# A change to a kernel

A Trainium2 kernel in raw Bass. Each change is traced through the code before it is run; then its result is given, and at the end why.

## The inputs

From the reference program:

~~~python
D_MODEL = 1024
BATCH = 1
SEQ = 512
DEPTH = 1
D_CONV = D_MODEL
CONV_WIDTH = 3
HEAD_DIM = 64
N_HEADS = D_MODEL // HEAD_DIM
N_KV_HEADS = N_HEADS // 8
GROUP = N_HEADS // N_KV_HEADS
WINDOW = 128
BLOCK = 128
N_BUCKETS = 32
MAX_DISTANCE = 128
D_FF = 4 * D_MODEL
EPS = 1e-6
NEG_INF = -1e30
Q_COLS = N_HEADS * HEAD_DIM
KV_COLS = N_KV_HEADS * HEAD_DIM
IN_COLS = 3 * D_CONV + Q_COLS + 2 * KV_COLS + 2 * D_MODEL
SPLITS = (D_CONV, 2 * D_CONV, 3 * D_CONV,
          3 * D_CONV + Q_COLS,
          3 * D_CONV + Q_COLS + KV_COLS,
          3 * D_CONV + Q_COLS + 2 * KV_COLS,
          3 * D_CONV + Q_COLS + 2 * KV_COLS + D_MODEL)
kernel_name = "hybrid_conv_swa_gated_block"
_drawn_inputs = setup_inputs
def setup_inputs(seed: int = 0) -> dict:
    key = jax.random.key(seed)
    ks = jax.random.split(key, 14)
    f32 = jnp.float32
    nrm = lambda k, shape, scale: jax.random.normal(k, shape, f32) * scale
    return {
        "x": nrm(ks[0], (BATCH, SEQ, D_MODEL), 1.0),
        "attn_norm_g": 1.0 + nrm(ks[1], (DEPTH, D_MODEL), 0.05),
        "w_in": nrm(ks[2], (DEPTH, D_MODEL, IN_COLS), D_MODEL ** -0.5),
        "conv_w": nrm(ks[3], (DEPTH, CONV_WIDTH, D_CONV), CONV_WIDTH ** -0.5),
        "w_conv_out": nrm(ks[4], (DEPTH, D_CONV, D_MODEL), D_CONV ** -0.5),
        "attn_sinks": nrm(ks[5], (DEPTH, N_HEADS), 0.5),
        "rel_bias": nrm(ks[6], (N_BUCKETS, N_HEADS), 0.5),
        "w_attn_out": nrm(ks[7], (DEPTH, Q_COLS, D_MODEL), Q_COLS ** -0.5),
        "w_o": nrm(ks[8], (DEPTH, D_MODEL, D_MODEL), D_MODEL ** -0.5),
        "mlp_norm_g": 1.0 + nrm(ks[9], (DEPTH, D_MODEL), 0.05),
        "w_up": nrm(ks[10], (DEPTH, D_MODEL, D_FF), D_MODEL ** -0.5),
        "w_down": nrm(ks[11], (DEPTH, D_FF, D_MODEL), D_FF ** -0.5),
        "final_norm_g": 1.0 + nrm(ks[12], (D_MODEL,), 0.05),
    }
def setup_inputs(seed=0):
    import zlib
    import numpy as np
    out = dict(_drawn_inputs(seed))
    spreads = {}
    factors = {'attn_sinks': 8.0}
    for name, (base, spread) in spreads.items():
        noise = np.random.default_rng([zlib.crc32(name.encode()), seed]).standard_normal(out[name].shape)
        drawn = base * np.exp(spread * noise) if base else spread * noise
        out[name] = __import__('jax').numpy.asarray(drawn.astype(out[name].dtype))
    for name, factor in factors.items():
        out[name] = (out[name] * factor).astype(out[name].dtype)
    return out
~~~

## The kernel

This version passes the check below. Parts that the changes do not touch are left out, as marked.

~~~python
from contextlib import ExitStack
import numpy as np
import concourse.bass as bass
from concourse import mybir
F32 = mybir.dt.float32
F32R = mybir.dt.float32r
ALU = mybir.AluOpType
ACT = mybir.ActivationFunctionType
P = 128
D = 1024
T = 512
KT = D // P
TB = T // P
HEADS, KV, HD = 16, 2, 64
# ... lines 15 to 28 left out
GC, GA, CO, AO, WO = range(5)
M1, N2, M6, M5, M7, M3, N4 = range(7)
# ... lines 31 to 60 left out
def part_no(s, i):
    return 7 * PARTED.index(s) + i
# ... lines 63 to 69 left out
def slot_of(s, i):
    n = part_no(s, i)
    return PART_SLOTS[n] if n < len(PART_SLOTS) else n % 3
def part_before(s, i):
    n, slots = part_no(s, i), [slot_of(p, k) for p in PARTED for k in range(7)]
    before = [m for m in range(n) if slots[m] == slots[n]]
# ... lines 76 to 115 left out
def build(nc, x, attn_norm_g, w_in, conv_w, w_conv_out, attn_sinks, rel_bias, w_attn_out, w_o,
          mlp_norm_g, w_up, w_down, final_norm_g, out):
    ctx = ExitStack()
    with ctx:
# ... lines 120 to 153 left out
        s_hi_tile = [place(f"s_hi_tile{i}", [P, 4, 2 * P], F32R, offset=o) for i, o in enumerate(slot_at)]
        s_lo_tile = [place(f"s_lo_tile{i}", [P, 4, 2 * P], F32R, offset=o + 2 * 4 * 4 * P) for i, o in enumerate(slot_at)]
# ... lines 156 to 199 left out
        eps = place("eps", [P, 1])
# ... lines 201 to 205 left out
        rms3 = place("rms3", [P, 3, TB])
# ... lines 207 to 216 left out
        bank = [pair[i // 2][:, i % 2, :] for i in range(8)]
# ... lines 218 to 246 left out
        mix_t, mix_ready = sem("mix_t"), sem("mix_ready")
# ... lines 248 to 259 left out
        squared, s_sum, s_hi, s_lo = sem("squared"), sem("s_sum"), sem("s_hi"), sem("s_lo")
# ... lines 261 to 274 left out
        def f32(ap):
            return ap.bitcast(F32)
# ... lines 277 to 312 left out
        def part_source(s, i):
            return {M1: a_part(s, 0, 0), N2: a_part(s, 0, 1), M6: sum_of(s, 2), M5: sum_of(s, 1),
                    M7: a_part(s, 1, 0), M3: a_part(s, 0, 1), N4: a_part(s, 1, 1)}[i]
# ... lines 316 to 321 left out
        def gate_part(i):
            if i == M6:
                return g_hi, g_lo
            if i in HS:
                slot = {M5: 0, M7: 1, M3: 2}[i]
                return s_hi_tile[slot], s_lo_tile[slot]
            a, b = {M1: (0, 0), N2: (0, 1), N4: (1, 1)}[i]
            return [four_of(h[:, part, :, :], a, b) for part in range(2)]
        def four(r):
            return pair[r][:, :, :].rearrange("p a (b n) -> p (a b) n", b=2)
# ... lines 332 to 338 left out
        def _(sp):
            def load_chunk(c, step, it, src):
# ... lines 341 to 346 left out
                dst = raw[n][:, :].rearrange("p (k n) -> p k n", k=src.shape[1])
                sp.dma_start(dst, src).then_inc(raw_in[n], 16)
# ... lines 349 to 439 left out
        def _(pool):
            g = nc.gpsimd
            g.memset(ident[:, :], 0.0).then_inc(ident_step, 1)
            g.memset(eps[:, :], EPS).then_inc(ident_step, 1)
# ... lines 444 to 493 left out
            for s in range(GA, STAGES):
                add_t3(s)
                if s == WO:
                    pool.wait_ge(s_lo, part_no(AO, M7) + 1)
# ... lines 498 to 511 left out
        def _(pe):
# ... lines 513 to 640 left out
            def residual_transposes(i, j, r):
                for k in range(4):
                    for b in range(2):
                        last = nc.tensor.transpose(four(r)[:, k, b * P:(b + 1) * P],
                                                   res[:, 2 * i + b, 512 * j + k * P:512 * j + (k + 1) * P], ident[:, :])
                last.then_inc(rt_ready, 1)
            def mixed_transposes(at_, r):
                i, j = CORNERS[at_]
                pe.wait_ge(mix_done, at_ + 1)
                pe.wait_ge(mix_ready, at_) if at_ in (1, 2) else None
                for k in range(4):
                    for b in range(2):
                        c = P * (k % 2)
                        last = nc.tensor.transpose(four(r)[:, k, b * P:(b + 1) * P],
# ... lines 655 to 667 left out
            def up_product(s, i, fresh, between=None):
                n, whi, wlo = weight_parts(s, i)
                acc = four(region(s, i))
# ... lines 671 to 691 left out
            def product(s, i, fresh, between={}):
# ... lines 693 to 695 left out
                else:
                    shi, slo = s_hi_tile[slot_of(s, i)], s_lo_tile[slot_of(s, i)]
# ... lines 698 to 702 left out
                for at_, (b, kind) in enumerate(order):
# ... lines 704 to 707 left out
                    if b == 0:
                        if kind == 0:
                            pe.wait_ge(m_hi, n + 1)
                            if s >= CO:
                                pe.wait_ge(s_hi, part_no(s, i) + 1)
                            elif i in HS:
                                pe.wait_ge(hs_in[HS.index(i)], 32)
                        elif kind == 1:
                            if s >= CO:
                                pe.wait_ge(s_lo, part_no(s, i) + 1)
# ... lines 718 to 745 left out
            for s in range(STAGES):
# ... lines 747 to 796 left out
                if s == WO:
                    pe.wait_ge(mix_ready, 3)
# ... lines 799 to 803 left out
                if s == WO:
                    pe.wait_ge(mix_ready, 4)
# ... lines 806 to 819 left out
        def _(act):
# ... lines 821 to 839 left out
            a(rms[:, 0, 0:1], eps[:, :], ACT.Sqrt)
            for b in range(TB):
# ... lines 842 to 845 left out
                a(rms[:, 0, b:b + 1], ssq[:, b:b + 1], ACT.Sqrt, bias=eps[:, :], scale=1.0 / D).then_inc(root_done, 1)
# ... lines 847 to 889 left out
                    last = a(vs[:, kb, :, 0, :], block_values(n, kb), ACT.Copy)
                last.then_inc(vs_hi, 1)
            def exponentials(n, qd):
                wait(act, shift_ready, 4 * n + (qd + 1))
                for i in range(4):
                    v = pr[:, qd % 2, i, P:2 * P]
                    a(v, v, ACT.Exp, bias=neg_m[:, qd % 2, i:i + 1], accum_out=den[:, qd % 2, i:i + 1])
                a(snk_d[:, qd % 2, :], snk_d[:, qd % 2, :], ACT.Exp).then_inc(exp_ready, 1)
            def probs_hi(n, qd):
                wait(act, pv_ready, 4 * n + qd)
                wait(act, t_ready, 4 * n + (qd + 1))
                a(pt[:, 0, 1, :], bank[B_PT][:, :], ACT.Copy).then_inc(pt_hi, 1)
            def lo_share(n, qd):
                wait(act, pv_ready, 4 * n + (qd + 1))
                a(pv_low[:, :], bank[B_PV][HD:2 * HD, :], ACT.Copy).then_inc(low_out, 1)
            def high_part(s, i):
                n, name = unit(s, i), MOVING[i]
                if name in ("T2", "T4"):
                    act.wait_ge(t_sum, 2 * s + ("T2", "T4").index(name) + 1)
                else:
                    act.wait_ge({"B11": b11_in, "B22": b22_in, "B21": b21_in, "T1": t1_in,
                                 "T3": t3_in}[name], 16 * (s + 1))
                if n == 0:
                    wait_strip(act, S_MIX + 9)
                elif n == 1:
                    act.wait_ge(lo_ready, 2 * S_OUT)
                else:
                    wait_used(act, *divmod(n - 2, 7))
                a(high[n % 2][:, :], home_raw[home_of(s, name)][:, :], ACT.Copy).then_inc(m_hi, 1)
            def mixer_block(n, it, before):
                if before is not None:
                    probs_hi(before, 2)
                stage_queries(n)
                hi_chunks(S_MIX + 1, 3, it)
                if before is not None:
                    lo_share(before, 2)
                for j in range(2):
                    act.wait_ge(half_ready[j], at(lambda v: v + 1, 5, 3, it))
                    a(ta[:, j, :], bank[j][:, :], ACT.Copy).then_inc(free_act[j], 1)
                    if j == 0 and before is not None:
                        probs_hi(before, 3)
                hi_chunks(S_MIX + 2, 3, it)
                if before is not None:
                    lo_share(before, 3)
                exponentials(n, 0)
                stage_values(n)
                exponentials(n, 1)
                if before is None:
                    act.wait_ge(hs_out, 16 * 8)
                probs_hi(n, 0)
                if it == TB - 1:
                    high_part(GC, M1)
                else:
                    hi_chunks(S_MIX + 3, 3, it)
                exponentials(n, 2)
                lo_share(n, 0)
                probs_hi(n, 1)
                if it == TB - 1:
                    high_part(GC, N2)
                lo_share(n, 1)
                exponentials(n, 3)
            mixer_block(0, 0, None)
            with act.Fori(1, TB - 1) as n:
                mixer_block(n, Pass(n, 1, TB - 1), n - 1)
            mixer_block(TB - 1, TB - 1, TB - 2)
            def gate(s, at_):
                i, j = CORNERS[at_]
                if at_ == 0 and s == GA:
                    wait_used(act, s, N2)
                    src = four(region(s, N2))
                elif at_ < 3:
                    act.wait_ge(summed, summed_no(s, at_ + 1))
                    src = (zc11, zc22, zc12)[at_]
                else:
                    wait_used(act, s, N4)
                    src = four(region(s, N4))
                if s == GC and at_ == 0:
                    act.wait_ge(logits, QUADS * TB)
                dst = four_of(mixed, i, j) if s == GC else attn_gate(at_)
                a(dst, src[:, :, :], ACT.Sigmoid).then_inc(gate_done, 1)
            def mixed_copy(at_):
                i, j = CORNERS[at_]
                act.wait_ge(mix_t, at_ + 1)
                a(four_of(mixed, i, j), four((3, 3, 3, 0)[at_])[:, :, :], ACT.Copy).then_inc(mix_ready, 1)
            def s_high(s, i):
                at_ = part_no(s, i)
                if i in (M1, N2, N4):
                    if s == CO:
                        for j in range(2):
                            act.wait_ge(free_dve[j], frees("D", j, S_OUT - 1))
                    elif s == AO:
                        act.wait_ge(pv_out, QUADS * TB)
                    elif s == WO:
                        act.wait_ge(mix_t, 4) if i == N2 else act.wait_ge(mix_ready, {M1: 2, N4: 1}[i])
                    else:
                        act.wait_ge(squared, 4 * ((s - 6) // 2) + {M1: 1, N4: 2, N2: 3}[i])
                else:
                    act.wait_ge(sums(s), sums_before(s) + {M7: 1, M6: 2, M5: 3, M3: 4}[i])
                wait_used(act, *part_before(s, i))
                src = four(0) if (s, i) == (WO, N2) else part_source(s, i)
                a(s_hi_tile[slot_of(s, i)][:, :, :], src[:, :, :], ACT.Copy).then_inc(s_hi, 1)
            def seed(s):
                if s == AO:
                    act.wait_ge(gated, 3)
                else:
                    act.wait_ge(gate_done, 4 * s)
                for b in range(2):
                    act.wait_ge(prod, 14 * s + 2 * M1 + b + 1)
                    a(pair[region(s, N2)][:, b, :], pair[region(s, M1)][:, b, :], ACT.Copy
                      ).then_inc((half_copied, copied)[b], 1)
            def copy_out(s, dst, i, scale=1.0):
                act.wait_ge(prod, 14 * s + 2 * i + 2)
                if s == GC:
                    act.wait_ge(conv1, 6 * TB)
                    for j in range(2):
                        act.wait_ge(free_dve[j], frees("D", j, S_OUT - 1))
                elif s == AO:
                    act.wait_ge(gated, {M5: 2, M6: 4}[i])
                elif s > WO and i in (M1, M6):
                    act.wait_ge(s_lo, part_no(s - 1, {M1: M6, M6: M5}[i]) + 1)
                a(dst[:, :, :], four(region(s, i))[:, :, :], ACT.Copy, scale=scale).then_inc(copied, 1)
            probs_hi(3, 2)
            copy_out(GC, zc11, M1)
            high_part(GC, M6)
            lo_share(3, 2)
            probs_hi(3, 3)
            high_part(GC, M5)
            lo_share(3, 3)
            copy_out(GC, zc12, M6, -1.0)
            high_part(GC, M7)
            gate(GC, 0)
            high_part(GC, M3)
            copy_out(GC, zc22, M5)
            high_part(GC, N4)
            high_part(GA, M1)
            gate(GC, 1)
            high_part(GA, N2)
            gate(GC, 2)
            gate(GC, 3)
            seed(GA)
            high_part(GA, M6)
            high_part(GA, M5)
            copy_out(GA, zc12, M6, -1.0)
            gate(GA, 0)
            s_high(CO, M1)
            high_part(GA, M7)
            s_high(CO, N2)
            high_part(GA, M3)
            copy_out(GA, zc22, M5)
            s_high(CO, M6)
            high_part(GA, N4)
            s_high(CO, M5)
            gate(GA, 1)
            high_part(CO, M1)
            s_high(CO, M7)
            gate(GA, 2)
            high_part(CO, N2)
            gate(GA, 3)
            seed(CO)
            high_part(CO, M6)
            s_high(CO, M3)
            high_part(CO, M5)
            copy_out(CO, zc12, M6, -1.0)
            s_high(CO, N4)
            high_part(CO, M7)
            s_high(AO, M1)
            high_part(CO, M3)
            copy_out(CO, zc22, M5)
            s_high(AO, N2)
            high_part(CO, N4)
            s_high(AO, M6)
            high_part(AO, M1)
            high_part(AO, N2)
            seed(AO)
            high_part(AO, M6)
            s_high(AO, M5)
            high_part(AO, M5)
            s_high(AO, M7)
            copy_out(AO, zc12, M6, -1.0)
            high_part(AO, M7)
            s_high(AO, M3)
            s_high(AO, N4)
            high_part(AO, M3)
            copy_out(AO, zc22, M5)
            mixed_copy(0)
            high_part(AO, N4)
            high_part(WO, M1)
            mixed_copy(1)
            s_high(WO, M1)
# ... lines 1079 to 1086 stand in the diff
                    a(dst[:, k, :], four(r)[:, k, :], ACT.Copy,
                      scale=pcol[:, g2 + 4 * j + k:g2 + 4 * j + k + 1]).then_inc(h2_raw, 1)
            def h2_high(i):
                src = {M1: h2_a11, N2: h2_a12, N4: h2_a22}.get(i, h2_sum[i])
                if i in (M1, N2, N4):
                    act.wait_ge(h2_raw, {M1: 4, N2: 12, N4: 8}[i])
                else:
                    act.wait_ge(h2_sums, {M7: 1, M6: 2, M5: 3, M3: 4}[i])
                if i in (M5, M3):
                    act.wait_ge(h2_ready, {M5: M1, M3: N2}[i] + 1)
                a(h2_hi[i][:, :, :], src[:, :, :], ACT.Copy).then_inc(h2_split, 1)
            def square_part(n, b, ch, ready):
                act.wait_ge(drained, ready)
                wait(act, ss2_ready, n)
                a(ty[:, 0, :], res[:, b, 512 * ch:512 * ch + 512], ACT.Square,
                  accum_out=ss2[:, ch, b:b + 1]).then_inc(ss2_ready, 1)
            def square(s, at_):
                src, i, j = ((zc11, 0, 0), (zc22, 1, 1), (zc12, 0, 1), (zc11, 1, 0))[at_]
                act.wait_ge(relu_done, 4 * ((s - 5) // 2) + at_ + 1)
                if at_ == 0:
                    act.wait_ge(s_lo, part_no(s - 1, N4) + 1)
                a(a_part(s, i, j), src[:, :, :], ACT.Square).then_inc(squared, 1)
            def sum_squares(b, ch, part):
                a(tz[:, 0, 0:512], res[:, b, 512 * ch:512 * ch + 512], ACT.Square,
                  accum_out=ss3[:, part, b:b + 1]).then_inc(ss3_ready, 1)
            def early_squares(b):
# ... lines 1113 to 1120 stand in the diff
            high_part(WO, M7)
            raw_corner(0, h2_a11, 0, 0)
            h2_high(M1)
            square_part(0, 0, 0, 2)
            square_part(1, 1, 0, 2)
            high_part(WO, M3)
            s_high(WO, M3)
            high_part(WO, N4)
            s_high(WO, N4)
            square_part(2, 2, 1, 5)
            square_part(3, 3, 1, 5)
            high_part(WO + 1, M1)
            raw_corner(1, h2_a22, 1, 0)
            raw_corner(2, h2_a12, 1, 3)
            h2_high(N2)
            for s in range(WO + 1, STAGES, 2):
                first = s == WO + 1
                high_part(s, N2)
                if first:
                    square_part(4, 0, 1, 6)
                    square_part(5, 1, 1, 6)
                    raw_corner(3, h2_a21, 0, 2)
                high_part(s, M6)
                if first:
                    h2_high(M6)
                copy_out(s, zc11, M1)
                if first:
                    square_part(6, 2, 0, 7)
                    square_part(7, 3, 0, 8)
                    h2_high(M5)
                high_part(s, M5)
                if first:
                    act.wait_ge(rr2_step, 1)
                    a(rr2[:, 0, :], ss2[:, 2, :], ACT.Sqrt, bias=eps[:, :], scale=1.0 / D).then_inc(rr2_step, 1)
                if first:
                    h2_high(M7)
                else:
                    square(s, 0)
                high_part(s, M7)
                copy_out(s, zc12, M6, -1.0)
                if first:
                    act.wait_ge(rrow_t, 1)
                    a(rrow[:, :], bank[7], ACT.Copy).then_inc(rrow_ready, 1)
                    h2_high(M3)
                    h2_high(N4)
                    square(s, 0)
                s_high(s + 1, M1)
                high_part(s, M3)
                copy_out(s, zc22, M5)
                high_part(s, N4)
                square(s, 1)
                high_part(s + 1, M1)
                square(s, 2)
                s_high(s + 1, N2)
                high_part(s + 1, N2)
                square(s, 3)
                high_part(s + 1, M6)
                s_high(s + 1, M6)
                high_part(s + 1, M5)
                s_high(s + 1, M5)
                high_part(s + 1, M7)
                s_high(s + 1, M7)
                high_part(s + 1, M3)
                s_high(s + 1, M3)
                if s + 2 >= STAGES:
                    act.wait_ge(s_lo, part_no(STAGES - 1, M5) + 1)
                    for b in range(2):
                        early_squares(b)
                high_part(s + 1, N4)
                s_high(s + 1, N4)
                if s + 2 < STAGES:
                    high_part(s + 2, M1)
            for b in range(2, TB):
                early_squares(b)
            act.wait_ge(ss3_ready, TB)
            a(rms3[:, 0, :], ss3[:, 0, :], ACT.Identity, bias=eps[:, :], scale=1.0 / D).then_inc(root3_part, 1)
            act.wait_ge(root3_part, 1)
            def root_of(b):
                act.wait_ge(drained, drained_before(STAGES - 1) + 6 + b)
                act.wait_ge(ss3_ready, TB + b)
                sum_squares(b, 1 - early(b), 1)
                act.wait_ge(ss3_ready, TB + b + 1)
                a(rms3[:, 1, b:b + 1], ss3[:, 1, b:b + 1], ACT.Sqrt, bias=rms3[:, 0, b:b + 1],
                  scale=1.0 / D).then_inc(root3_done, 1)
            def scale_early(b):
# ... lines 1206 to 1211 left out
                a(res[:, b, 512 * ch:512 * ch + 512], res[:, b, 512 * ch:512 * ch + 512], ACT.Copy,
                  scale=rms3[:, 2, b:b + 1]).then_inc(out_early[b], 1)
# ... lines 1214 to 1223 left out
        def _(dve):
# ... lines 1225 to 1232 left out
            for b in range(TB):
# ... lines 1234 to 1236 left out
                dst, src = (xn[:, b, :], xn[:, b, :]) if b < TB - 1 else (diag[:, :], ident[:, :])
                v.tensor_scalar(dst, src, rms[:, 1, b:b + 1], None, ALU.mult).then_inc(xn_ready, 1)
# ... lines 1239 to 1256 left out
            for kg in range(KV):
                src = slice(HD * kg, HD * kg + HD)
                dve.wait_ge(k_hi, 2 * kg + 2)
                for up in range(2):
                    i = v.scalar_tensor_tensor(out=klo[HD * up:HD * up + HD, kg, :], in0=bank[1][src, :],
                                               scalar=SCALE, in1=f32(khi[src, kg, :]), op0=ALU.mult,
# ... lines 1263 to 1376 left out
            def conv_gate(n, it, j):
                dve.wait_ge(half_ready[j], at(lambda w: w + 1, 7, 3, it))
                wait(dve, conv1, n * 6 + (3 * j + 3))
                v.tensor_tensor(y[:, cols(n * 2 + j, 1), :], bank[j][:, :].rearrange("p (a n) -> p a n", a=1),
                                ty[:, j:j + 1, :], ALU.mult).then_inc(free_dve[j], 1)
            def sum_t2(s):
                if s == WO:
                    dve.wait_ge(s_lo, part_no(AO, N4) + 1)
                elif s:
                    wait_used(dve, s - 1, M6)
                dve.wait_ge(b11_in, 16 * (s + 1))
                dve.wait_ge(t3_in, 16 * (s + 1))
                t2, b11, t3 = (home_raw[home_of(s, n)][:, :] for n in ("T2", "B11", "T3"))
                v.tensor_tensor(t2, b11, t3, ALU.add).then_inc(t_sum, 1)
            def sum_t4(s):
                if s == GC:
                    wait_strip(dve, S_OUT - 1)
                elif s == GA:
                    wait_used(dve, GC, M1)
                elif s < WO:
                    wait_used(dve, s - 1, N4)
                elif s == WO:
                    wait_used(dve, AO, M7)
                elif s > WO + 1:
                    wait_used(dve, s - 2, N4)
                dve.wait_ge(b21_in, 16 * (s + 1))
                dve.wait_ge(t_sum, 2 * s + 1)
                t4, b21, t2 = (home_raw[home_of(s, n)][:, :] for n in ("T4", "B21", "T2"))
                v.tensor_tensor(t4, b21, t2, ALU.add).then_inc(t_sum, 1)
            def low_part(s, i):
                n, home = unit(s, i), home_of(s, MOVING[i])
                dve.wait_ge(m_hi, n + 1)
                v.tensor_tensor(home_lo[home][:, :], home_raw[home][:, :], f32(high[n % 2][:, :]),
                                ALU.subtract).then_inc(m_lo, 1)
            def mixer_block(n, it, before):
                first = before is None
                if not first:
                    probs_lo(before, 2)
                    normalise(before, 3)
                stage_queries(n)
                lo_chunks(S_MIX + 1, 3, it)
                if not first:
                    attention_out(before, 2)
                add_bias(n, 0)
                if not first:
                    probs_lo(before, 3)
                lo_chunks(S_MIX + 2, 3, it)
                if not first:
                    attention_out(before, 3)
                add_bias(n, 1)
                normalise(n, 0)
                stage_values(n)
                conv(n, it, 0)
                probs_lo(n, 0)
                conv(n, it, 1)
                normalise(n, 1)
                add_bias(n, 2)
                if it == TB - 1:
                    sum_t2(GC)
                    low_part(GC, M1)
                else:
                    lo_chunks(S_MIX + 3, 3, it)
                attention_out(n, 0)
                if first:
                    dve.wait_ge(hs_out, 16 * 8)
                conv_gate(n, it, 0)
                probs_lo(n, 1)
                normalise(n, 2)
                add_bias(n, 3)
                conv_gate(n, it, 1)
                attention_out(n, 1)
            dve.wait_ge(bias_in, 16)
            dve.wait_ge(v_ready, 1)
            v.tensor_tensor(vdif[:, :, :], vnat[:, 0:TB - 1, :], vnat[:, 1:TB, :], ALU.subtract).then_inc(v_ready, 1)
            dve.wait_ge(v_ready, 2)
            dve.wait_ge(zeroed, N_ZEROED)
            mixer_block(0, 0, None)
            with dve.Fori(1, TB - 1) as n:
                mixer_block(n, Pass(n, 1, TB - 1), n - 1)
            mixer_block(TB - 1, TB - 1, TB - 2)
# ... lines 1457 to 1465 stand in the diff
                    for j in range(2):
                        dve.wait_ge(free_dve[j], frees("D", j, S_OUT - 1))
                elif s == AO:
                    dve.wait_ge(pv_out, QUADS * TB)
                elif s == WO:
                    dve.wait_ge(mix_ready, 3)
                else:
                    dve.wait_ge(squared, 4 * ((s - 4) // 2))
                v.tensor_tensor(a_part(s, 1, 0), a_part(s, 0, 0), a_part(s, 1, 0), ALU.subtract).then_inc(sums(s), 1)
            def s2(s):
                dve.wait_ge(sums(s), sums_before(s) + 1)
                if s == CO:
                    wait_strip(dve, S_OUT - 1)
                elif s == AO:
                    dve.wait_ge(gate_done, 1)
                v.scalar_tensor_tensor(out=sum_of(s, 2)[:, :, :], in0=a_part(s, 1, 1), scalar=-1.0, in1=a_part(s, 1, 0),
                                       op0=ALU.mult, op1=ALU.subtract).then_inc(sums(s), 1)
            def s1(s):
                dve.wait_ge(sums(s), sums_before(s) + 2)
                if s == AO:
                    wait_used(dve, GA, N4)
                v.tensor_tensor(sum_of(s, 1)[:, :, :], a_part(s, 0, 0), sum_of(s, 2)[:, :, :], ALU.add).then_inc(sums(s), 1)
# ... lines 1488 to 1493 stand in the diff
                wait(dve, drained, drained_before(s) + k)
                v.tensor_tensor(corner(i, j), corner(i, j), pair[region(s, after)][:, :, :], op).then_inc(drained, 1)
            def drain_n4(s, b):
                before = drained_before(s) + 6 + b + (1 if s == STAGES - 1 else 0)
                dve.wait_ge(prod, 14 * s + 2 * N4 + b + 1)
                dve.wait_ge(drained, before)
                r = res[:, 2 + b, 0:512]
                v.tensor_tensor(r, r, pair[region(s, N4)][:, b, :], ALU.add).then_inc(drained, 1)
            def drain_last_m3(b):
                s = STAGES - 1
                dve.wait_ge(prod, 14 * s + 2 * M3 + b + 1)
                dve.wait_ge(drained, drained_before(s) + 5 + b)
                r = res[:, b, 512:D]
                v.tensor_tensor(r, r, pair[region(s, M3)][:, b, :], ALU.add).then_inc(drained, 1)
            def h2_low(i):
                src = {M1: h2_a11, N2: h2_a12, N4: h2_a22}.get(i, h2_sum[i])
                dve.wait_ge(h2_split, i + 1)
                v.tensor_tensor(h2_lo[i][:, :, :], src[:, :, :], f32(h2_hi[i][:, :, :]), ALU.subtract).then_inc(h2_ready, 1)
            def h2_s3_s2():
                dve.wait_ge(h2_raw, 16)
                v.tensor_tensor(h2_sum[M7][:, :, :], h2_a11[:, :, :], h2_a21[:, :, :], ALU.subtract).then_inc(h2_sums, 1)
                dve.wait_ge(h2_sums, 1)
                v.scalar_tensor_tensor(out=h2_sum[M6][:, :, :], in0=h2_a22[:, :, :], scalar=-1.0, in1=h2_sum[M7][:, :, :],
                                       op0=ALU.mult, op1=ALU.subtract).then_inc(h2_sums, 1)
            def h2_s1_s4():
                dve.wait_ge(h2_sums, 2)
                v.tensor_tensor(h2_sum[M5][:, :, :], h2_a11[:, :, :], h2_sum[M6][:, :, :], ALU.add).then_inc(h2_sums, 1)
                v.tensor_tensor(h2_sum[M3][:, :, :], h2_a12[:, :, :], h2_sum[M6][:, :, :], ALU.add).then_inc(h2_sums, 1)
            def token_sums():
                dve.wait_ge(ss2_ready, 2 * TB)
                v.tensor_tensor(ss2[:, 2, :], ss2[:, 0, :], ss2[:, 1, :], ALU.add).then_inc(rr2_step, 1)
            def token_factors():
                dve.wait_ge(rr2_step, 2)
                v.reciprocal(rr2[:, 1, :], rr2[:, 0, :]).then_inc(rr2_step, 1)
                dve.wait_ge(rr2_step, 3)
                v.tensor_copy(rbc[:, :, :], rr2[:, 1, :].rearrange("p (b n) -> p b n", n=1).to_broadcast([P, TB, P])
                              ).then_inc(rbc_ready, 1)
            def sum_c11(s):
                dve.wait_ge(copied, 3 * up_no(s) + 1)
                dve.wait_ge(prod, 14 * s + 2 * N2 + 2)
                v.tensor_tensor(zc11[:, :, :], zc11[:, :, :], four(region(s, N2)),
                                ALU.add).then_inc(summed, 1)
            def sum_c22(s):
                dve.wait_ge(copied, 3 * up_no(s) + 3)
                dve.wait_ge(prod, 14 * s + 2 * M7 + 2)
                v.tensor_tensor(zc22[:, :, :], zc22[:, :, :], four(region(s, M7)),
                                ALU.subtract).then_inc(summed, 1)
            def sum_c12(s):
                dve.wait_ge(prod, 14 * s + 2 * M3 + 2)
                v.tensor_tensor(zc12[:, :, :], zc12[:, :, :], four(region(s, M3)),
                                ALU.add).then_inc(summed, 1)
            def branch(s, at_):
                if at_ in (1, 2):
                    dve.wait_ge(summed, summed_no(s, at_ + 1))
                    return (zc11, zc22, zc12)[at_]
                i = N4 if at_ else N2
                wait_used(dve, s, i)
                return four(region(s, i))
            def gate_conv(at_):
                src = branch(CO, at_)
                dve.wait_ge(gate_done, at_ + 1)
                u = four_of(mixed, *CORNERS[at_])
                v.tensor_tensor(u, u, src[:, :, :], ALU.mult).then_inc(gated, 1)
            def gate_attn(at_):
                src = branch(AO, at_)
                dve.wait_ge(gate_done, 4 + at_ + 1)
                u = attn_gate(at_)
                v.tensor_tensor(u, u, src[:, :, :], ALU.mult).then_inc(weighed, 1)
            def merge(at_):
                dve.wait_ge(weighed, at_ + 1)
                dve.wait_ge(gated, (1, 2, 4, 4)[at_])
                u = four_of(mixed, *CORNERS[at_])
                v.tensor_tensor(u, u, attn_gate(at_), ALU.add).then_inc(mix_done, 1)
            def relu(s, at_):
                z, src, i = ((zc11, zc11, 0), (zc22, zc22, 1), (zc12, zc12, 0), (zc11, four(region(s, N4)), 1))[at_]
                if at_ < 3:
                    dve.wait_ge(summed, summed_no(s, at_ + 1))
                else:
                    dve.wait_ge(prod, 14 * s + 2 * N4 + 2)
                    dve.wait_ge(squared, 4 * ((s - 5) // 2) + 1)
                factors = rrow[:, 2 * P * i:2 * P * i + 2 * P].rearrange("p (a n) -> p a n", a=1).to_broadcast([P, 4, 2 * P])
                v.scalar_tensor_tensor(out=z[:, :, :], in0=src[:, :, :], scalar=0.0, in1=factors, op0=ALU.max,
# ... lines 1576 to 1579 left out
            normalise(3, 3)
            low_part(GC, M6)
            probs_lo(3, 3)
            attention_out(3, 2)
            sum_c11(GC)
            low_part(GC, M5)
            attention_out(3, 3)
            low_part(GC, M7)
            s3(CO)
            low_part(GC, M3)
            sum_c22(GC)
            low_part(GC, N4)
            sum_t2(GA)
            low_part(GA, M1)
            sum_c12(GC)
            sum_t4(GA)
            low_part(GA, N2)
            s2(CO)
            s1(CO)
            low_part(GA, M6)
            s3(AO)
            low_part(GA, M5)
            s2(AO)
            low_part(GA, M7)
            s_low(CO, M1)
            low_part(GA, M3)
            s_low(CO, N2)
            s4(CO)
            sum_c22(GA)
            sum_t2(CO)
            low_part(GA, N4)
            sum_c12(GA)
            s_low(CO, M6)
            low_part(CO, M1)
            s_low(CO, M5)
            sum_t4(CO)
            low_part(CO, N2)
            s_low(CO, M7)
            low_part(CO, M6)
            gate_conv(0)
            s1(AO)
            low_part(CO, M5)
            s_low(CO, M3)
            s_low(CO, N4)
            low_part(CO, M7)
            sum_t2(AO)
            low_part(CO, M3)
            sum_c22(CO)
            s_low(AO, M1)
            low_part(CO, N4)
            gate_conv(1)
            s_low(AO, N2)
            low_part(AO, M1)
            sum_c12(CO)
            gate_conv(3)
            sum_t4(AO)
            low_part(AO, N2)
            gate_conv(2)
            s_low(AO, M6)
            low_part(AO, M6)
            s4(AO)
            gate_attn(0)
            s_low(AO, M5)
            low_part(AO, M5)
            merge(0)
            s_low(AO, M7)
            low_part(AO, M7)
            s_low(AO, M3)
            s_low(AO, N4)
            low_part(AO, M3)
            sum_t2(WO)
            sum_c22(AO)
            gate_attn(1)
            merge(1)
            low_part(AO, N4)
            sum_c12(AO)
            gate_attn(2)
            merge(2)
            s_low(WO, M1)
            low_part(WO, M1)
# ... lines 1660 to 1667 stand in the diff
            drain(WO, 0, 0, 0, M1, ALU.add)
            s_low(WO, M6)
            low_part(WO, M6)
            s1(WO)
            drain(WO, 1, 0, 0, N2, ALU.add)
            s4(WO)
            s_low(WO, M5)
            low_part(WO, M5)
            s_low(WO, M7)
            drain(WO, 2, 0, 1, M6, ALU.subtract)
            low_part(WO, M7)
            dve.wait_ge(res_in[1], 16)
            drain(WO, 3, 1, 1, M5, ALU.add)
            h2_low(M1)
            low_part(WO, M3)
            s_low(WO, M3)
            drain(WO, 4, 1, 1, M7, ALU.subtract)
            low_part(WO, N4)
            s_low(WO, N4)
            drain(WO, 5, 0, 1, M3, ALU.add)
            sum_t2(WO + 1)
            low_part(WO + 1, M1)
            drain_n4(WO, 0)
            sum_t4(WO + 1)
            drain_n4(WO, 1)
            h2_low(N2)
            low_part(WO + 1, N2)
            h2_s3_s2()
            h2_s1_s4()
            h2_low(M6)
            low_part(WO + 1, M6)
            token_sums()
            h2_low(M5)
            token_factors()
            low_part(WO + 1, M5)
            sum_c11(WO + 1)
            h2_low(M7)
            low_part(WO + 1, M7)
            dve.wait_ge(rrow_ready, 1)
            relu(WO + 1, 0)
            h2_low(M3)
            h2_low(N4)
            s_low(WO + 2, M1)
            sum_t2(WO + 2)
            low_part(WO + 1, M3)
            def factor(b):
                dve.wait_ge(root3_done, b + 1)
                v.reciprocal(rms3[:, 2, b:b + 1], rms3[:, 1, b:b + 1]).then_inc(fin_step, 1)
            def gain(b):
                dve.wait_ge(ss3_ready, b + 1)
                ch = early(b)
                r = res[:, b, 512 * ch:512 * ch + 512]
                v.tensor_tensor(r, r, gfin[:, 512 * ch:512 * ch + 512], ALU.mult).then_inc(gained_late, 1)
            def scale_late(b):
                dve.wait_ge(fin_step, b + 1)
                ch = 1 - early(b)
                r = res[:, b, 512 * ch:512 * ch + 512]
                v.scalar_tensor_tensor(out=r, in0=r, scalar=rms3[:, 2, b:b + 1], in1=gfin[:, 512 * ch:512 * ch + 512],
                                       op0=ALU.mult, op1=ALU.mult).then_inc(out_late, 1)
            for s in range(WO + 1, STAGES, 2):
                last = s + 2 > STAGES - 1
                if s > WO + 1:
                    drain(s - 1, 5, 1, 0, N4, ALU.add)
                    low_part(s, N2)
                    low_part(s, M6)
                    sum_c11(s)
                    relu(s, 0)
                    low_part(s, M5)
                    low_part(s, M7)
                    s_low(s + 1, M1)
                    low_part(s, M3)
                    sum_t2(s + 1)
                sum_c22(s)
                low_part(s, N4)
                relu(s, 1)
                sum_t4(s + 1)
                sum_c12(s)
                relu(s, 2)
                low_part(s + 1, M1)
                relu(s, 3)
                s_low(s + 1, N2)
# ... lines 1749 to 1755 left out
                s_low(s + 1, M6)
# ... lines 1757 to 1762 left out
                s_low(s + 1, M5)
                low_part(s + 1, M5)
                drain(s + 1, 1 + more, 0, 1, M6, ALU.subtract)
                s_low(s + 1, M7)
                low_part(s + 1, M7)
                drain(s + 1, 2 + more, 1, 1, M5, ALU.add)
                s_low(s + 1, M3)
# ... lines 1770 to 1773 left out
                s_low(s + 1, N4)
# ... lines 1775 to 1794 left out
            v.tensor_scalar(res[:, 2, 512:D], res[:, 2, 512:D], rms3[:, 2, 2:3], None, ALU.mult).then_inc(out_early[2], 1)
# ... lines 1796 to 1814 left out
~~~

## The check

Each version is built for the chip and then run in the instruction-level simulator with its race detector on. The run must end, and the outputs must be finite and agree with the reference within bounds. A version can fail by a data race, a semaphore race, a deadlock, NaN or inf, wrong values, a read of memory that it has not written, or a refusal by the build. The simulator fills memory that was never written with NaN and refuses most reads of bytes that still belong to an earlier tile. The race detector takes semaphore waits and drains, with what follows from them, as order. Queue order serves between TensorE's matmuls and transposes, except in the row-tile case below; on another engine it does not order a compute instruction's write after an earlier compute instruction's read, whatever the distance. It also counts as data races, when nothing orders them, two engines on one PSUM bank and 32-partition quadrant, reads included; two matmuls from different row tiles of one tiling mode into one bank and quadrant; and two Pool instructions in which different Q7 cores both read or both write the same 16 partitions, the cores being counted from each operand's start partition. A wait on an engine's compute instruction covers its earlier compute instructions. Most reads of SBUF or PSUM bytes last written under another tensor's name are refused, padding included.

## Change 1, to the kernel above

~~~diff
--- before.py
+++ after.py
@@ -1079,8 +1079,8 @@
             high_part(WO, N2)
             mixed_copy(2)
             s_high(WO, N2)
+            high_part(WO, M6)
             mixed_copy(3)
-            a(rms3[:, 1, 0:1], eps[:, :], ACT.Sqrt)
             def raw_corner(at_, dst, j, r):
                 act.wait_ge(rt_ready, at_ + 1)
                 for k in range(4):
@@ -1113,8 +1113,8 @@
                 act.wait_ge(drained, drained_before(STAGES - 1) + (2 if b < 2 else 5))
                 wait(act, ss3_ready, b)
                 sum_squares(b, early(b), 0)
-            high_part(WO, M6)
             s_high(WO, M6)
+            a(rms3[:, 1, 0:1], eps[:, :], ACT.Sqrt)
             high_part(WO, M5)
             s_high(WO, M5)
             s_high(WO, M7)
@@ -1457,9 +1457,8 @@
             def s_low(s, i):
                 slot = slot_of(s, i)
                 dve.wait_ge(s_hi, part_no(s, i) + 1)
-                if (s, i) == (WO, N2):
-                    dve.wait_ge(mix_ready, 4)
-                v.tensor_tensor(s_lo_tile[slot][:, :, :], part_source(s, i)[:, :, :], f32(s_hi_tile[slot][:, :, :]),
+                src = four(0) if (s, i) == (WO, N2) else part_source(s, i)
+                v.tensor_tensor(s_lo_tile[slot][:, :, :], src[:, :, :], f32(s_hi_tile[slot][:, :, :]),
                                 ALU.subtract).then_inc(s_lo, 1)
             def s3(s):
                 if s == CO:
@@ -1488,6 +1487,8 @@
             def s4(s):
                 dve.wait_ge(sums(s), sums_before(s) + 3)
                 dve.wait_ge(s_lo, part_no(s, N2) + 1)
+                if s == WO:
+                    dve.wait_ge(mix_ready, 4)
                 v.tensor_tensor(a_part(s, 0, 1), a_part(s, 0, 1), sum_of(s, 2)[:, :, :], ALU.add).then_inc(sums(s), 1)
             def drain(s, k, i, j, after, op):
                 dve.wait_ge(prod, 14 * s + 2 * after + 2)
@@ -1660,8 +1661,8 @@
             gate_attn(3)
             merge(3)
             sum_t4(WO)
+            s_low(WO, N2)
             low_part(WO, N2)
-            s_low(WO, N2)
             s3(WO)
             s2(WO)
             dve.wait_ge(res_in[0], 16)
~~~

### Trace

1. Hunks, in order.
   - ACT: `high_part(WO, M6)` moves ahead of `mixed_copy(3)` (`high`, `m_hi`). The dummy `Sqrt` into `rms3[:, 1, 0:1]` moves after `s_high(WO, M6)`.
   - DVE `s_low`: for (WO, N2) the `mix_ready` 4 wait goes, and the source becomes `four(0)` (PSUM pair 0, banks 0 and 1) instead of `part_source`.
   - DVE `s4`: gains `mix_ready` 4 for WO.
   - DVE order: `s_low(WO, N2)` now precedes `low_part(WO, N2)`.

2. Does moving `high_part(WO, M6)` upset the `m_hi` count or its buffer? Calls still run M1, N2, M6, M5, so the count keeps its meaning. M6 is index 2, so with n = 7·WO + 2, `wait_used(act, *divmod(n - 2, 7))` asks for the end of (WO, M1), which last used `high[n % 2]`. The buffer is protected.

3. Can that wait deadlock? ACT now holds `mixed_copy(3)` until product (WO, M1) ends. PE has `pe.wait_ge(mix_ready, 3)` and later `pe.wait_ge(mix_ready, 4)`. If the second preceded product (WO, M1), a cycle would close. Lines 799 to 806 are left out, so its place is not visible. The inputs of M1 itself are available: `s_high(WO, M1)` and `high_part(WO, M1)` come earlier on ACT, and DVE issues `s_low(WO, M1)` and `low_part(WO, M1)` before `gate_attn(3)`. Two separate waits suggest that pair 3 and pair 0 are guarded at different products, but no printed line settles it.

4. The dummy Sqrt reads `eps`, set at the start, and writes a `rms3` cell that `root_of` rewrites much later on ACT, after intervening semaphore waits. Between its old and new places only ACT work moves. It affects no `s_hi` or `m_hi` count.

5. Is the new operand legal and written? `four(0)` comes from the transposes of `mixed_transposes(3)`. ACT `s_high(WO, N2)` waits `mix_t` 4 and copies it, and DVE waits `s_hi >= part_no(WO, N2) + 1`, so the data has arrived. The subtraction has one PSUM input and one SBUF input, which the Trainium skill's PSUM page permits for VectorE. Values match those of the SBUF copy.

6. Who else touches banks 0 and 1 then? ACT order is `s_high(WO, N2)`, `high_part(WO, M6)`, `mixed_copy(3)`. The last waits `mix_t` 4 and reads `four((3, 3, 3, 0)[3])`, that is `four(0)`, over all 128 partitions. DVE `s_low(WO, N2)` reads the same pair. Is DVE ordered after the ACT copy? Its wait on `s_hi` is met by the ACT instruction before the copy. The removed `mix_ready` 4 was the edge that ordered it. `sum_t4(WO)` waits only `wait_used(AO, M7)`, `b21_in` and `t_sum`, while `merge(3)` precedes the transposes. None implies `mixed_copy(3)`.

7. Is ACT ordered after the DVE read instead, through the inserted `high_part(WO, M6)`? Its waits are T2's `t_sum` 2·WO + 1, issued by DVE before `s_low(WO, N2)`, and the end of product (WO, M1). That product needs `s_lo` for M1, not for N2, and `m_lo` of unit M1, which DVE also issues earlier. So M1 can finish while DVE is still in `s_low(WO, N2)`. The `mixed_copy(3)` body has no `s_lo` wait. The pair is unordered both ways.

8. Do two reads matter? The Trainium skill's PSUM page says ScalarE and VectorE accesses to one bank and quadrant collide, reads against reads included. The check counts this as a data race.

9. Remaining places. `s4(WO)` overwrites `a_part(WO, 0, 1)`. Its new `mix_ready` 4 orders it after `mixed_copy(3)` writes that corner, and `s_lo` N2 is waited as well. `s3(WO)` keeps `mix_ready` 3 and uses the corners (0,0) and (1,0). For later PE writes to pair 0, product N2 waits for its `s_lo`, so products after N2 follow the new DVE read. The swap of `s_low` and `low_part` leaves both counts in order.

10. Weighing: the missing edge between `mixed_copy(3)` on ACT and `s_low(WO, N2)` on DVE, both reading banks 0 and 1, holds in the printed code. The deadlock of step 3 needs a placement in unseen lines and is less likely. The forecast is a PSUM bank conflict reported as a data race.

Verdict before the run: it fails with a data race (chance of passing: 7 in 100).

### Result

The version failed with a data race.

~~~text
PsumBankConflict: PSUM bank conflict (core 0): Activation READ(pair0) and the earlier DVE READ(pair0) both use PSUM bank 0, partitions 0-31, and nothing orders them: the earlier instruction is DVE instruction #530 and engine Activation is only synchronized with DVE instructions through #528.
Prior Instruction I-6933 : DVE TensorTensor wait:S[s_hi]>=16 out=[dt.float32r@s_lo_tile0_78_set:[[1024, 128], [1, 1024]]] in=[dt.float32@pair0_set:[[1024, 128], [1, 1024]], dt.float32@s_hi_tile0_73_set:[[1024, 128], [1, 1024]]] op=AluOpType.subtract  update:S[s_lo]++1
Current Instruction I-5581 : ACT Activation wait:S[mix_t]>=4 out=[dt.float32@mixed_65_set+256:[[4096, 128], [512, 4], [1, 256]]] in=[dt.float32@pair0_set:[[1024, 128], [1, 1024]], 0, 1, 0] func=ActivationFunctionType.Copy  update:S[mix_ready]++1
~~~

## Trying a fix

Steps 6 to 8 found this fault. DVE #530 waits `s_hi` 16, which is `part_no(WO, N2) + 1`, so it is `s_low(WO, N2)`. I-5581 is `mixed_copy(3)`, synchronized only through DVE #528. Its copy needs `s_lo` 16 first; a `mix_ready` wait in `s_low` would restore the delay that the change removed.

~~~diff
--- before.py
+++ after.py
@@ -971,4 +971,6 @@
                 i, j = CORNERS[at_]
                 act.wait_ge(mix_t, at_ + 1)
+                if at_ == 3:
+                    act.wait_ge(s_lo, part_no(WO, N2) + 1)
                 a(four_of(mixed, i, j), four((3, 3, 3, 0)[at_])[:, :, :], ACT.Copy).then_inc(mix_ready, 1)
             def s_high(s, i):
~~~

The copy now follows the DVE subtraction, and `mix_ready` 4 then covers both readers of pair 0 for later PE writes. DVE needs only `s_hi` 16 from ACT, issued before the copy, so the printed lines close no cycle. ACT reached the copy in the failing run, past `high_part(WO, M6)`, so the deadlock of step 3 did not occur. A left-out DMA or PE dependency or a later hidden race is the remaining risk. Chance of passing: 88 in 100.

The patched version passed the check.

The run confirms that the added wait removes the conflict and that no further fault shows; it was not run on a chip. The patch cures the fault and keeps the early PSUM read and the moved `high_part(WO, M6)`. It gives up only the overlap of the two reads: the copy, and ACT work behind it, now wait for the DVE subtraction. No other printed place needs mending. The try left open the left-out DMA and PE lines.

## Why change 1 failed

The deciding rule, stated by the check and by the Trainium skill's PSUM page, is that two engines on one bank and quadrant conflict when nothing orders their accesses, reads included. Both reads follow the PE transposes, but following the same event does not order them with each other.

In the earlier kernel `s_low(WO, N2)` read `part_source` after `mix_ready` 4, so DVE did not touch pair 0 there.

On a chip, by that page, reads that overlap in time raise `PSUM_COLLISION` and mostly return wrong data. Whether they overlap there is not run.

The trace in hindsight. The forecast was right, and steps 6 to 8 decided it. One detail is false: step 3 says that lines 799 to 806 are left out, but lines 804 and 805, which hold `pe.wait_ge(mix_ready, 4)`, are printed; only 799 to 803 and 806 onward are left out. Step 7's "Its waits are T2's `t_sum`" rests on `MOVING`, which is left out; the failing run bears out its conclusion that this wait does not cover `s_low`. Its sentence that M1 can finish while DVE is still in `s_low(WO, N2)` rests on the left-out order of the PE calls. Step 9's claim about later PE writes to pair 0 rests on left-out product and region lines. Step 3's possible deadlock is settled: ACT had already reached `mixed_copy(3)` in the failing run, and the patched version keeps the moved `high_part(WO, M6)` and ends.

To carry over. When a change redirects a read from an SBUF copy to the PSUM source and drops the wait on that copy, list every other engine that still reads or writes the same bank and quadrant and find what orders the two accesses, since unordered reads of one bank and quadrant conflict as well.
